# A change to a kernel

A Trainium2 kernel in Tile for eight cores. Each change is traced through the code before it is run; then its result is given, and at the end why.

## The inputs

From the reference program:

~~~python
D_MODEL = 1024
BATCH = 1
SEQ = 512
DEPTH = 2
GRID_W = 64
NA_HEADS = 8
NA_HEAD_DIM = 64
NA_WIN_ROWS = 8
NA_WIN_COLS = 16
NA_W = NA_HEADS * NA_HEAD_DIM
RET_HEADS = 4
RET_QK_DIM = 128
RET_V_DIM = 256
RET_CHUNK = 128
RET_QK_W = RET_HEADS * RET_QK_DIM
RET_V_W = RET_HEADS * RET_V_DIM
ROPE_BASE = 10000.0
IN_SIZES = (NA_W, NA_W, NA_W, RET_QK_W, RET_QK_W, RET_V_W, RET_V_W, D_MODEL, D_MODEL)
IN_SPLITS = tuple(int(s) for s in np.cumsum(IN_SIZES)[:-1])
D_IN = int(sum(IN_SIZES))
D_FF = 2816
CONV_W = 3
PLE_DIM = 256
LN_EPS = 1e-5
GN_EPS = 1e-6
DEEPNORM_ALPHA = (2.0 * DEPTH) ** 0.25
DEEPNORM_BETA = (8.0 * DEPTH) ** -0.25
kernel_name = "hybrid_na2d_retention_deepnorm_encoder"
_drawn_inputs = setup_float32
def setup_float32(seed: int = 0) -> dict:
    key = jax.random.key(0)
    ks = jax.random.split(key, 20)
    f32 = jnp.float32
    nrm = lambda k, shape: jax.random.normal(k, shape, f32)
    beta = DEEPNORM_BETA
    col_scale = np.ones((D_IN,), np.float32)
    col_scale[2 * NA_W:3 * NA_W] = beta
    v0 = 3 * NA_W + 2 * RET_QK_W
    col_scale[v0:v0 + RET_V_W] = beta
    gam = 1.0 - 2.0 ** (-5.0 - np.arange(RET_HEADS))
    base_logit = jnp.asarray(np.log(gam / (1.0 - gam)), f32)
    return {
        "x": nrm(ks[0], (BATCH, SEQ, D_MODEL)),
        "p": nrm(ks[1], (DEPTH, BATCH, SEQ, PLE_DIM)),
        "w_in": nrm(ks[2], (DEPTH, D_MODEL, D_IN)) * (D_MODEL ** -0.5) * jnp.asarray(col_scale),
        "na_rpb": 0.02 * nrm(ks[3], (DEPTH, NA_HEADS, 2 * NA_WIN_ROWS - 1, 2 * NA_WIN_COLS - 1)),
        "ret_decay_f": base_logit + 0.01 * nrm(ks[4], (DEPTH, RET_HEADS)),
        "ret_decay_b": base_logit + 0.01 * nrm(ks[5], (DEPTH, RET_HEADS)),
        "w_branch_a": nrm(ks[6], (DEPTH, NA_W, D_MODEL)) * (NA_W ** -0.5) * beta,
        "w_branch_b": nrm(ks[7], (DEPTH, RET_V_W, D_MODEL)) * (RET_V_W ** -0.5) * beta,
        "w_out": nrm(ks[8], (DEPTH, D_MODEL, D_MODEL)) * (D_MODEL ** -0.5) * beta,
        "ln1_g": 1.0 + 0.02 * nrm(ks[9], (DEPTH, D_MODEL)),
        "ln1_b": 0.02 * nrm(ks[10], (DEPTH, D_MODEL)),
        "w_up": nrm(ks[11], (DEPTH, D_MODEL, 2 * D_FF)) * (D_MODEL ** -0.5) * beta,
        "conv_w": nrm(ks[12], (DEPTH, CONV_W, 2 * D_FF)) * (CONV_W ** -0.5),
        "conv_b": 0.02 * nrm(ks[13], (DEPTH, 2 * D_FF)),
        "w_down": nrm(ks[14], (DEPTH, D_FF, D_MODEL)) * (D_FF ** -0.5) * beta,
        "w_ple_gate": nrm(ks[15], (DEPTH, D_MODEL, D_MODEL)) * (D_MODEL ** -0.5),
        "w_ple_proj": nrm(ks[16], (DEPTH, PLE_DIM, D_MODEL)) * (PLE_DIM ** -0.5) * beta,
        "ln2_g": 1.0 + 0.02 * nrm(ks[17], (DEPTH, D_MODEL)),
        "ln2_b": 0.02 * nrm(ks[18], (DEPTH, D_MODEL)),
    }
def setup_float32(seed=0):
    import zlib
    import numpy as np
    out = dict(_drawn_inputs(seed))
    spreads = {}
    factors = {'na_rpb': 54.139,
     'ret_decay_f': 22.664,
     'ret_decay_b': 22.888,
     'w_branch_a': 5.787,
     'conv_b': 8.0}
    for name, (base, spread) in spreads.items():
        noise = np.random.default_rng([zlib.crc32(name.encode()), seed]).standard_normal(out[name].shape)
        drawn = base * np.exp(spread * noise) if base else spread * noise
        out[name] = __import__('jax').numpy.asarray(drawn.astype(out[name].dtype))
    for name, factor in factors.items():
        out[name] = (out[name] * factor).astype(out[name].dtype)
    return out
def setup_inputs():
    return {k: jnp.asarray(v).astype(jnp.bfloat16) for k, v in setup_float32(0).items()}
~~~

## The kernel

This version passes the check below.

~~~python
import math
import numpy as np
import ml_dtypes
import concourse.bass as bass
import concourse.tile as tile
from concourse import mybir
BF = mybir.dt.bfloat16
F32 = mybir.dt.float32
ACT = mybir.ActivationFunctionType
ALU = mybir.AluOpType
AX = mybir.AxisListType
ET = mybir.EngineType
GROUPS = [list(range(8))]
ALPHA = (2.0 * 2) ** 0.25
FF = 352
FFC = ((0, 128), (128, 128), (256, 96))
LN_EPS, GN_EPS = 1e-5, 1e-6
NEG = -1e30
KEY0 = (0, 8, 24, 32)
LNX = "natural_log_exp_and_others"
def input_shard_spec():
    eight = ("core_a", "core_b", "hbm")
    return {
        "w_down": (None, eight, None),
        "w_ple_gate": (None, None, eight),
        "w_ple_proj": (None, None, eight),
        "na_rpb": (None, eight, None, None),
    }
def _tables():
    bf = ml_dtypes.bfloat16
    p = np.arange(128)
    ident = np.eye(128, dtype=np.float32)
    perm = (p[:, None] == (p[None, :] + 64) % 128).astype(np.float32)
    mean = np.full((128, 128), 1.0 / 256.0, np.float32)
    same = p[:, None] % 64 == p[None, :] % 64
    pair = np.where(same, 0.5, 0.0).astype(np.float32)
    diff = np.where(same, np.where(p[:, None] < 64, 0.5, -0.5), 0.0).astype(np.float32)
    inv = 10000.0 ** (-np.arange(64, dtype=np.float32) / np.float32(64))
    i = np.arange(512)
    pos = ((i // 8 % 8) * 64 + i // 64 * 8 + i % 8).astype(np.float32)
    ang = pos[None, :] * inv[p % 64][:, None]
    trig = np.stack([np.cos(ang), np.sin(ang) * np.where(p < 64, -1.0, 1.0)[:, None]], 1)
    u = np.arange(896)
    delta = (64 * (u // 8 % 8) + 8 * (u // 64) + u % 8 - 48)[None, :] - pos[:128][:, None]
    mask = np.zeros((128, 3, 32), np.float32)
    for v, t in enumerate((0, 1, 3)):
        c = (16 * t + 15 - p // 64 * 8 - p % 8)[:, None]
        kc = KEY0[t] + np.arange(32)[None, :]
        cs = np.clip(c - 8, 0, 48)
        mask[:, v, :] = np.where((kc >= cs) & (kc < cs + 16), 0.0, NEG)
    return (np.concatenate([ident, perm, mean, 8.0 * ident[::-1]], 1).astype(bf), np.concatenate([pair, diff, ident], 1), trig.astype(bf),
            delta.astype(np.float32), mask)
def kernel(tc, ins, outs):
    nc = tc.nc
    V, S, PE = nc.vector, nc.scalar, nc.tensor
    names = ("c_small", "c_pair", "c_trig", "c_delta", "c_mask")
    c_small, c_pair, c_trig, c_delta, c_mask = [
        nc.inline_tensor(a, name=n) for a, n in zip(_tables(), names)]
    dma = nc.sync.dma_start
    with tc.sbuf_pool(name="wt", bufs=1) as wp, tc.sbuf_pool(name="cst", bufs=1) as cp, \
            tc.sbuf_pool(name="act", bufs=1) as ap, tc.sbuf_pool(name="tmp", bufs=2) as tp, \
            tc.psum_pool(name="ps", bufs=8) as pp, \
            tc.manual_schedule(engines={ET.PE, ET.Activation, ET.DVE, ET.SP, ET.Pool}):
        def bank(name, shape=(128, 512), dt=F32):
            return pp.tile(list(shape), dt, name=name, tag="bank")
        S.preload_act_table_set(LNX)
        x = ins["x"]
        small = cp.tile([128, 512], BF, name="small")
        x_in = ap.tile([128, 4, 1024], BF, name="x_in", tag="r2a")
        for t in range(4):
            dma(out=x_in[:, t, :], in_=x[0, t * 128:t * 128 + 128, :])
            if t == 0:
                dma(out=small[:], in_=c_small[:, :])
        ident, perm, mean_m, flip = [small[:, i * 128:i * 128 + 128] for i in range(4)]
        pid = nc.sync.partition_id()
        head = pid // 2
        cb = cp.tile([128, 4], F32, name="cb")
        V.memset(cb[:, 0:1], LN_EPS)
        V.memset(cb[:, 1:2], GN_EPS)
        V.memset(cb[:, 2:3], -0.5 * math.log(128.0))
        W = [dict() for _ in range(2)]
        flight = []
        def hold(i, name):
            tc.add_manual_dep(i.ins, name, mybir.DependencyInfo(
                mybir.DependencyClass.Sync, mybir.DependencyReason.DATA), reason="pace loads")
        gate_on = []
        def paced(out, in_, depth=3):
            i = dma(out=out, in_=in_)
            if len(flight) >= depth:
                hold(i, flight[-depth])
            while gate_on:
                hold(i, gate_on.pop())
            flight.append(i.ins.name)
        def wtile(l, key, shape, tag=None):
            t = wp.tile(shape, BF, name=f"{key}{l}", tag=tag or f"{key}{l}")
            W[l][key] = t
            return t
        def kview(t):
            return t.rearrange("(k p) n -> p k n", p=128)
        def load_qk(l):
            wi = kview(ins["w_in"][l])
            t = wtile(l, "qk", [128, 8, 128])
            paced(t[:, :, 0:64], wi[:, :, bass.ds(pid * 64, 64)])
            paced(t[:, :, 64:128], wi[:, :, bass.ds(pid * 64 + 512, 64)])
        def load_r(l, which):
            wi = kview(ins["w_in"][l])
            if "r" not in W[l]:
                wtile(l, "r", [128, 8, 384])
            off = (head * 128 + 1536, head * 128 + 2048, pid * 128 + 3584)[which]
            paced(W[l]["r"][:, :, which * 128:which * 128 + 128], wi[:, :, bass.ds(off, 128)])
        def load_v(l):
            wi = kview(ins["w_in"][l])
            t = wtile(l, "v", [128, 8, 192])
            paced(t[:, :, 0:64], wi[:, :, bass.ds(pid * 64 + 1024, 64)])
            paced(t[:, :, 64:192], wi[:, :, bass.ds(pid * 128 + 2560, 128)])
        def load_gate(l):
            wi = kview(ins["w_in"][l])
            t = wtile(l, "gate", [128, 8, 256])
            for s in range(2):
                paced(t[:, :, s * 128:s * 128 + 128], wi[:, :, bass.ds(pid * 128 + 4608 + s * 1024, 128)])
        def load_a(l):
            t = wtile(l, "a", [128, 4, 1024], "a")
            for i in range(4):
                paced(t[:, i, :], kview(ins["w_branch_a"][l])[:, i, :])
        def load_sq(l, key, src):
            t = wtile(l, key, [128, 8, 1024], key)
            for k in range(8):
                paced(t[:, k, :], kview(ins[src][l])[:, k, :])
        def load_up(l):
            wu = kview(ins["w_up"][l])
            t = wtile(l, "up", [128, 8, 2 * FF], "up")
            for s in range(2):
                for i in range(2):
                    paced(t[:, 4 * i:4 * i + 4, s * FF:(s + 1) * FF], wu[:, 4 * i:4 * i + 4, bass.ds(pid * FF + s * 2816, FF)])
        def load_pg(l):
            t = wtile(l, "pg", [128, 8, 128])
            paced(t[:], kview(ins["w_ple_gate"][l]))
        def load_dn(l):
            t = wtile(l, "dn", [128, 3, 1024], "dn")
            for i, (o, n) in enumerate(FFC):
                paced(t[0:n, i, :], ins["w_down"][l][o:o + n, :])
        load_qk(0)
        pad = tc.dram_tile([1024], BF, name="pad")
        zero = cp.tile([1, 48], BF, name="zero")
        V.memset(zero[:], 0.0)
        dma(out=pad[16:978].rearrange("(l n) -> l n", l=2)[:, 0:465], in_=ins["na_rpb"].rearrange("l h a b -> l (h a b)"))
        pa = pad[:]
        dma(out=bass.AP(pa.tensor, pa.offset, [[1, 1], [481, 3], [1, 16]]), in_=zero[:].rearrange("p (a b) -> p a b", a=3))
        mask = cp.tile([128, 3, 32], F32, name="mask")
        dec = cp.tile([128, 2, 2], BF, name="dec")
        delta = ap.tile([128, 896], F32, name="delta", tag="r1")
        trig = cp.tile([128, 2, 512], BF, name="trig")
        pair = cp.tile([128, 384], F32, name="pair")
        xr = x[0].rearrange("(r c) f -> r c f", c=64)
        ident_f = pair[:, 256:384]
        x_own = cp.tile([128, 512], BF, name="x_own")
        load_r(0, 0)
        dma(out=mask[:], in_=c_mask[:, :, :])
        window = []
        for l in range(2):
            t = ap.tile([128, 272], BF, name=f"window{l}")
            for i in range(2):
                dma(out=t[64 * i:64 * i + 64, 0:265],
                    in_=bass.AP(pa.tensor, pa.offset + l * 481 + 8 * i, [[31, 8], [1, 8], [1, 265]]))
            window.append(t)
        dma(out=trig[:], in_=c_trig[:, :, :])
        load_r(0, 1)
        for i, nm in enumerate(("ret_decay_f", "ret_decay_b")):
            dma(out=dec[:, i, :], in_=ins[nm][:, bass.ds(head, 1)].rearrange("l o -> o l").partition_broadcast(128))
        dma(out=delta[:], in_=c_delta[:, :])
        load_v(0)
        load_r(0, 2)
        load_gate(0)
        for hf in range(2):
            dma(out=x_own[hf * 64:hf * 64 + 64, :], in_=xr[:, bass.ds(pid * 8, 8), hf * 512:hf * 512 + 512])
        dma(out=pair[:], in_=c_pair[:, :])
        load_a(0)
        grep = cp.tile([128, 4, 2, 512], BF, name="grep")
        def load_grep(i, nm):
            for hf in range(2):
                dma(out=grep[hf * 64:hf * 64 + 64, i, :, :],
                    in_=ins[nm][:, hf * 512:hf * 512 + 512].partition_broadcast(64))
        load_grep(0, "ln1_g")
        load_grep(1, "ln1_b")
        load_sq(0, "b", "w_branch_b")
        cwr = cp.tile([8, 2, FF], BF, name="cwr")
        p_in = ap.tile([128, 2, 4, 256], BF, name="p_in", tag="pin")
        wpp = cp.tile([128, 2, 2, 128], BF, name="wpp")
        def exchange(pairs, **pattern):
            with tc.collective(replica_groups=GROUPS, shared_outs=[o for o, _ in pairs], sems=len(pairs)) as cc:
                incs = [cc.remote_dma_broadcast_einops(o, i, remote_sem=s, **pattern)
                        for (o, i), s in zip(pairs, cc.sems)]
                for (o, _), s, inc in zip(pairs, cc.sems, incs):
                    cc.wait_inc(s, inc, acquire=[o])
        def warm(n):
            wb = bank("warm")
            for i in range(n):
                PE.matmul(wb[:, 0:384], ident, small[:], start=True, stop=True)
        def x_views(xT):
            views = [t[:].rearrange("p r (k t) -> p r k t", k=4) for t in xT]
            rows = [t[:].rearrange("p R (k r c) -> p k r R c", k=4, r=8) for t in xT]
            f = lambda k, a=0, n=8: views[(k % 4) // 2][:, a:a + n, (k // 4) * 2 + k % 2, :]
            f.rows = lambda k: rows[(k % 4) // 2][:, (k // 4) * 2 + k % 2, :, :, :]
            return f
        def gather_x(src):
            xo, xT = [], []
            for h in range(2):
                tr = bank("tr", (128, 2, 2, 64), BF)
                for jj in range(2):
                    j = 2 * h + jj
                    PE.transpose(tr[:, jj, :, :], src[:, j * 128:(j + 1) * 128], ident)
                t = ap.tile([128, 4, 64], BF, name=f"xo{h}", tag=f"xo{h}")
                (V.tensor_copy if h else S.copy)(
                    t[:].rearrange("p (h j) t -> p h j t", h=2), tr[:].rearrange("p j h t -> p h j t"))
                xo.append(t)
                xT.append(ap.tile([128, 8, 256], BF, name=f"xT{h}", tag=f"xT{h}"))
            exchange([(xT[h][:], xo[h][:].rearrange("p k t -> p (k t)")) for h in range(2)],
                     repeat="R p f -> S p R f")
            return x_views(xT)
        KORD = (0, 1, 4, 5, 2, 3, 6, 7)
        xT = [ap.tile([128, 8, 256], BF, name=f"xT{h}", tag=f"xT{h}") for h in range(2)]
        for t in range(4):
            for h in range(2):
                tr = bank("tr", (128, 4, 128), BF)
                for kk in range(4):
                    j = (kk // 2) * 4 + 2 * h + kk % 2
                    PE.transpose(tr[:, kk, :], x_in[:, t, j * 128:j * 128 + 128], ident)
                for i in range(2):
                    (V.tensor_copy if h else S.copy)(
                        xT[h][:].rearrange("p R (k r c) -> p k r R c", k=4, r=8)[:, :, 2 * t + i],
                        tr[:, :, 64 * i:64 * i + 64].rearrange("p k (R c) -> p k R c", R=8))
        xk = x_views(xT)
        bias_t = []
        def bias_table(l):
            be = cp.tile([128, 3, 4, 8, 8], BF, name=f"be{l}")
            wa = window[l][:]
            for v, u0 in enumerate((16, 8, 0)):
                V.tensor_tensor(
                    be[:, v], bass.AP(wa.tensor, wa.offset + u0, [wa.ap[0], [8, 4], [31, 8], [1, 8]]),
                    mask[:, v, :].rearrange("p (R c) -> p R c", R=4).unsqueeze(2).broadcast_to((128, 4, 8, 8)), op=ALU.add)
            bias_t.append(be)
        dec_t = []
        lg = cp.tile([128, 4], F32, name="lg")
        nlg = cp.tile([128, 2], F32, name="nlg")
        def decay_logs():
            sp = cp.tile([128, 4], F32, name="sp")
            decv = dec[:].rearrange("p a l -> p (a l)")
            S.activation(sp[:], decv, ACT.Abs)
            S.activation(sp[:], sp[:], ACT.Exp, scale=-1.0)
            S.activation(sp[:], sp[:], ACT.Ln, bias=1.0)
            V.tensor_scalar(lg[:], decv, 0.0, None, ALU.min)
            V.tensor_tensor(lg[:], lg[:], sp[:], op=ALU.subtract)
            V.tensor_scalar(nlg[:], lg[:, 2:4], -1.0, None, ALU.mult)
        def decay_table(l):
            t1 = ap.tile([128, 896], F32, name="t1", tag="s2a")
            V.tensor_scalar(t1[:], delta[:], 0.0, lg[:, l:l + 1], ALU.max, ALU.mult)
            t2 = ap.tile([128, 896], F32, name="t2", tag="s2b")
            V.tensor_scalar(t2[:], delta[:], 0.0, nlg[:, l:l + 1], ALU.min, ALU.mult)
            V.tensor_tensor(t1[:], t1[:], t2[:], op=ALU.add)
            dt_ = cp.tile([128, 896], BF, name=f"dt{l}")
            S.activation(dt_[:], t1[:], ACT.Exp, bias=cb[:, 2:3])
            dec_t.append(dt_)
        cw = cp.tile([128, 3, 2, 8], F32, name="cw")
        def conv_table():
            cwp = bank("cwp", (128, 3, 2, 8), BF)
            for i, (o, n) in enumerate(FFC):
                for s in range(2):
                    PE.transpose(cwp[0:n, i, s, :], cwr[:, s, o:o + n], ident[0:8, 0:8])
            for i, (o, n) in enumerate(FFC):
                V.tensor_copy(cw[0:n, i, :, :], cwp[0:n, i, :, :])
        ppT = []
        def ple_table(l):
            pt = ap.tile([128, 2, 512], BF, name=f"pt{l}", tag="hg")
            for kk in range(2):
                tb = bank("tb", (128, 4, 128), BF)
                for t in range(4):
                    PE.transpose(tb[:, t, :], p_in[:, l, t, kk * 128:kk * 128 + 128], ident)
                S.copy(pt[:, kk, :], tb[:].rearrange("p t n -> p (t n)"))
            pb = bank("pb")
            for kk in range(2):
                PE.matmul(pb[:], wpp[:, l, kk, :], pt[:, kk, :], start=(kk == 0), stop=(kk == 1))
            pr = cp.tile([128, 512], F32, name=f"pr{l}")
            S.mul(pr[:].rearrange("p (R r c) -> p r R c", R=8, c=8), pb[:].rearrange("p (r R c) -> p r R c", R=8, c=8), 0.5)
            ppT.append(pr)
        def tok(t):
            return t.rearrange("p (s t) -> p s t", s=8)
        def residual(zs):
            lo = 0
            for z in zs:
                n = z.shape[1]
                PE.matmul(z[:], ident_f, xa[:, lo:lo + n], start=True, stop=False, skip_group_check=True)
                lo += n
        def layer_norm(zs, ln, l, last):
            sv = bank("sv", (128, 2))
            PE.matmul(sv[:, 0:1], pair[:, 0:128], cb[:, 0:1], start=True, stop=False, skip_group_check=True)
            st = tp.tile([128, len(zs), 6], F32, name="st")
            cols, lo = [], 0
            for i, z in enumerate(zs):
                V.bn_stats(st[:, i, :], z[:])
                cols.append(slice(lo, lo + z.shape[1]))
                lo += z.shape[1]
            mv = tp.tile([128, 2], F32, name="mv")
            V.bn_aggr(mv[:], st[:].rearrange("p a b -> p (a b)"))
            sm_ = bank("sm_", (128, 1))
            PE.matmul(sv[:, 1:2], pair[:, 128:256], mv[:, 0:1], start=True, stop=True, skip_group_check=True)
            PE.matmul(sv[:, 0:1], pair[:, 0:128], mv[:, 1:2], start=False, stop=True, skip_group_check=True)
            PE.matmul(sm_[:], pair[:, 0:128], mv[:, 0:1], start=True, stop=True)
            rs = tp.tile([128, 2], F32, name="rs")
            S.activation(rs[:, 0:1], sv[:, 1:2], ACT.Square)
            S.activation(rs[:, 1:2], sv[:, 0:1], ACT.Ln, bias=rs[:, 0:1])
            S.activation(rs[:, 0:1], rs[:, 1:2], ACT.Exp, scale=-0.5)
            rs = rs[:, 0:1]
            mm = tp.tile([128, 1], F32, name="mm")
            V.tensor_copy(mm[:], sm_[:])
            g, b = grep[:, ln * 2, l, :], grep[:, ln * 2 + 1, l, :]
            t = tp.tile([128, 512], F32, name="t", bufs=1)
            for z, c in zip(zs, cols):
                V.scalar_tensor_tensor(t[:, c], z[:], mm[:], g[:, c], ALU.subtract, ALU.mult)
            y = tp.tile([128, 512], BF, name="y", bufs=1)
            for c in (slice(0, 256), slice(256, 512)):
                V.scalar_tensor_tensor(y[:, c], t[:, c], rs, b[:, c], ALU.mult, ALU.add)
            if last:
                return y
            xk = gather_x(y)
            nxa = ap.tile([128, 512], F32, name="xa", tag="xa", bufs=2)
            V.scalar_tensor_tensor(t[:], t[:], rs, b, ALU.mult, ALU.add)
            V.tensor_scalar(nxa[:], t[:], ALPHA, None, ALU.mult)
            return xk, nxa
        bias_table(0)
        send1 = ap.tile([128, 8, 192], BF, name="send1")
        V.memset(send1[64:128, :, 128:192], 0.0)
        for l in range(2):
            w = W[l]
            pT = ap.tile([128, 2, 4, 128], BF, name="pT")
            sd = ap.tile([128, 4, 512], BF, name="sd")
            at = ap.tile([128, 4608], BF, name="at", tag="r2a")
            rbs = [at[:, 512 * i:512 * i + 512] for i in range(2)]
            ros = [at[:, 1024 + 512 * i:1536 + 512 * i] for i in range(2)]
            qT, kT = at[0:64, 2048:2560], at[0:64, 2560:3072]
            vs = at[:, 3072:3840].rearrange("p (t n) -> p t n", t=4)
            vs2 = at[:, 3840:4032].rearrange("p (t n) -> p t n", t=3)
            flight_pe = []
            def proj(wt, lo):
                b_ = bank("proj")
                for i, k in enumerate(KORD):
                    mmi = PE.matmul(b_[:], wt[:, k, lo:lo + 128], xk(k), start=(i == 0), stop=(i == 7))
                flight_pe.append(mmi.ins.name)
                return b_
            def scores(g):
                sc = bank("sc", (128, 2, 256))
                for i in range(2):
                    t = 2 * g + i
                    PE.matmul(sc[:, i, :], qT[:, t * 128:t * 128 + 128], kT[:, KEY0[t] * 8:KEY0[t] * 8 + 256],
                              start=True, stop=False)
                    PE.matmul(sc[:, i, :], flip, bias_t[l][:, (0, 1, 1, 2)[t]].rearrange("p a b c -> p (a b c)"), start=False, stop=True)
                return sc
            smx = {}
            def softmax_a(g, sc):
                mx = tp.tile([128, 2], F32, name="mx", bufs=2)
                V.tensor_reduce(mx[:], sc[:], AX.X, ALU.max)
                V.tensor_scalar(mx[:], mx[:], -0.125, None, ALU.mult)
                pe = tp.tile([128, 2, 256], BF, name="pe", bufs=2)
                sm = tp.tile([128, 2], F32, name="sm", bufs=2)
                for i in range(2):
                    S.activation(pe[:, i, :], sc[:, i, :], ACT.Exp, bias=mx[:, i:i + 1], scale=0.125,
                                 accum_out=sm[:, i:i + 1])
                smx[g] = (pe, sm)
            def softmax_b(g):
                pe, sm = smx[g]
                V.reciprocal(sm[:], sm[:])
                for i in range(2):
                    V.tensor_scalar(pe[:, i, :], pe[:, i, :], sm[:, i:i + 1], None, ALU.mult)
            def rotate_b(i):
                rr = bank("rr")
                PE.matmul(rr[:], perm, rbs[i], start=True, stop=True)
                t1 = tp.tile([128, 512], BF, name="rt1", bufs=1)
                V.tensor_tensor(t1[:], rbs[i], trig[:, 0, :], op=ALU.mult)
                t2 = tp.tile([128, 512], BF, name="rt2", bufs=1)
                V.tensor_tensor(t2[:], rr[:], trig[:, 1, :], op=ALU.mult)
                V.tensor_tensor(ros[i], t1[:], t2[:], op=ALU.add)
            qkp = proj(w["qk"], 0)
            if l == 1:
                gate_on.append(flight_pe[-1])
                load_sq(1, "o", "w_out")
                load_up(1)
                load_dn(1)
            S.copy(qT, qkp[0:64, :])
            V.tensor_copy(kT, qkp[64:128, :])
            rq = proj(w["r"], 0)
            S.copy(rbs[0], rq[:])
            softmax_a(0, scores(0))
            if l == 0:
                decay_logs()
            rk = proj(w["r"], 128)
            rotate_b(0)
            S.copy(rbs[1], rk[:])
            softmax_a(1, scores(1))
            softmax_b(0)
            for t in range(4):
                vp = bank("vp", (128, 192))
                for i, k in enumerate(KORD):
                    for e in range(2):
                        PE.matmul(vp[e * 64:e * 64 + 64, :], xk(k, 2 * t + e, 1), w["v"][:, k, :],
                                  start=(i == 0), stop=(i == 7))
                if t == 0:
                    rotate_b(1)
                S.copy(vs[:, t, :], vp[:])
                if l == 0 and t == 0:
                    decay_table(0)
            softmax_b(1)
            for e in range(2):
                V.tensor_copy(vs2[e * 64:e * 64 + 64, :, :], vs[64 - e * 64:128 - e * 64, e:e + 3, 0:64])
            spp = []
            for j in range(4):
                sp_ = bank("sp_")
                PE.matmul(sp_[:], ros[1][:, j * 128:j * 128 + 128], ros[0], start=True, stop=True)
                V.tensor_tensor(sd[:, j, :], sp_[:], dec_t[l][:, 384 - 128 * j:896 - 128 * j], op=ALU.mult)
            for g in range(2):
                tb = bank("ptb", (128, 4, 128), BF)
                for i in range(4):
                    PE.transpose(tb[:, i, :], smx[g][0][:, i // 2, (i % 2) * 128:(i % 2) * 128 + 128], ident)
                (S.copy if g else V.tensor_copy)(pT[:, g, :, :], tb[:])
            gp = proj(w["r"], 256)
            th = tp.tile([128, 512], F32, name="th", tag="ct0")
            S.activation(th[:], gp[:], ACT.Exp, scale=-1.0)
            S.activation(th[:], th[:], ACT.Ln, bias=1.0)
            S.activation(th[:], th[:], ACT.Exp, scale=-1.0)
            V.tensor_tensor(send1[:, :, 64:128], tok(gp[:]), tok(th[:]), op=ALU.mult)
            yap = bank("yap", (64, 512))
            for t in range(4):
                va = (vs[:, 0:2, 0:64], vs2[:, 0:2, :], vs2[:, 1:3, :], vs[:, 2:4, 0:64])[t]
                for kk in range(2):
                    PE.matmul(yap[:, t * 128:t * 128 + 128], va[:, kk, :], pT[:, t // 2, 2 * (t % 2) + kk, :],
                              start=(kk == 0), stop=(kk == 1))
            V.tensor_copy(send1[0:64, :, 128:192], tok(yap[:]))
            op_ = bank("op_")
            for j in range(4):
                PE.matmul(op_[:], vs[:, j, 64:192], sd[:, j, :], start=(j == 0), stop=(j == 3))
            S.copy(send1[:, :, 0:64], tok(op_[:]))
            r1 = ap.tile([128, 8, 192], BF, name="r1", tag="r1")
            exchange([(r1[:], send1[:])], rearrange="R p S f -> S p R f")
            if l == 0:
                xa = ap.tile([128, 512], F32, name="xa", tag="xa", bufs=2)
                V.tensor_scalar(xa[:], x_own[:], ALPHA, None, ALU.mult)
                decay_table(1)
            sendg = ap.tile([128, 8, 128], BF, name="sendg")
            rg = ap.tile([128, 8, 128], BF, name="rg")
            o, sg = r1[:, :, 0:64], r1[:, :, 64:128]
            gs = bank("gs", (128, 4, 64))
            def sigmoid(s, gb):
                e = tp.tile([128, 512], F32, name="ge", tag=f"ct{s}")
                S.activation(e[:], gb[:], ACT.Exp, scale=-1.0)
                S.activation(e[:], e[:], ACT.Ln, bias=1.0)
                S.activation(sendg[:, :, s * 64:s * 64 + 64], tok(e[:]), ACT.Exp, scale=-1.0)
            sigmoid(0, proj(w["gate"], 0))
            ya2 = ap.tile([128, 4, 64], BF, name="ya2")
            S.copy(ya2[0:64, :, :], r1[0:64, 0::2, 128:192])
            S.copy(ya2[64:128, :, :], r1[0:64, 1::2, 128:192])
            g1 = bank("proj")
            for i, k in enumerate(KORD):
                if i == 4:
                    for e in range(2):
                        PE.matmul(gs[:], mean_m, o[:, e::2, :], start=(e == 0), stop=(e == 1))
                mmi = PE.matmul(g1[:], w["gate"][:, k, 128:256], xk(k), start=(i == 0), stop=(i == 7))
                if i == 0 and l == 0:
                    gate_on.append(mmi.ins.name)
                    load_sq(0, "o", "w_out")
                    load_up(0)
                    for s in range(2):
                        for ll in range(2):
                            dma(out=cwr[ll * 3:ll * 3 + 3, s, :], in_=ins["conv_w"][ll][:, bass.ds(pid * FF + s * 2816, FF)])
                        dma(out=cwr[6:8, s, :], in_=ins["conv_b"][:, bass.ds(pid * FF + s * 2816, FF)])
                    for ll in range(2):
                        dma(out=p_in[:, ll, :, :], in_=ins["p"][ll, 0].rearrange("(t p) n -> p t n", p=128))
                        dma(out=wpp[:, ll, :, :], in_=kview(ins["w_ple_proj"][ll]))
                    load_pg(0)
                    load_grep(2, "ln2_g")
                    load_grep(3, "ln2_b")
                    load_dn(0)
            oc = tp.tile([128, 8, 64], BF, name="oc", bufs=1)
            osq = tp.tile([128, 8, 64], BF, name="osq", bufs=1)
            for e in range(2):
                V.tensor_tensor(oc[:, e::2, :], o[:, e::2, :], gs[:], op=ALU.subtract)
                V.tensor_tensor(osq[:, e::2, :], oc[:, e::2, :], oc[:, e::2, :], op=ALU.mult)
            ab = bank("ab", (128, 8, 64))
            for j in range(8):
                for r in range(4):
                    PE.matmul(ab[:, j, :], w["a"][:, r, j * 128:j * 128 + 128], ya2[:, r, :],
                              start=(r == 0), stop=(r == 3))
            gv = bank("gv", (128, 4, 64))
            for e in range(2):
                PE.matmul(gv[:], mean_m, osq[:, e::2, :], start=(e == 0), stop=(e == 1))
            rst = tp.tile([128, 4, 64], F32, name="rst", bufs=1)
            S.activation(rst[:], gv[:], ACT.Ln, bias=cb[:, 1:2])
            S.activation(rst[:], rst[:], ACT.Exp, scale=-0.5)
            sigmoid(1, g1)
            exchange([(rg[:], sendg[:])], rearrange="R p S f -> S p R f")
            yps = [bank("yp", (128, 256)) for _ in range(2)]
            residual(yps)
            yb = tp.tile([128, 8, 64], BF, name="yb", bufs=1)
            V.tensor_tensor(oc[:], oc[:], sg, op=ALU.mult)
            for e in range(2):
                V.tensor_tensor(yb[:, e::2, :], oc[:, e::2, :], rst[:], op=ALU.mult)
            m_a = tp.tile([128, 8, 64], BF, name="m_a", bufs=1)
            V.tensor_tensor(m_a[:], ab[:], rg[:, :, 0:64], op=ALU.mult)
            mg = tp.tile([128, 8, 64], BF, name="mg", bufs=1)
            for q in range(2):
                bb = bank("bb", (128, 4, 64))
                for j in range(4):
                    for r in (0, 2, 4, 6, 1, 3, 5, 7):
                        PE.matmul(bb[:, j, :], w["b"][:, r, (4 * q + j) * 128:(4 * q + j) * 128 + 128], yb[:, r, :],
                                  start=(r == 0), stop=(r == 7))
                qs = slice(4 * q, 4 * q + 4)
                V.tensor_tensor(mg[:, qs, :], bb[:], rg[:, qs, 64:128], op=ALU.mult)
                V.tensor_tensor(mg[:, qs, :], mg[:, qs, :], m_a[:, qs, :], op=ALU.add)
            for pc in range(2):
                for k in range(8):
                    for hf in range(2):
                        c0 = hf * 512 + pc * 256
                        PE.matmul(yps[pc][hf * 64:hf * 64 + 64, :], mg[:, k, :], w["o"][:, k, c0:c0 + 256],
                                  start=False, stop=(k == 7), skip_group_check=True)
            xk, xa = layer_norm(yps, 0, l, False)
            S.preload_act_table(ACT.Gelu_apprx_tanh)
            if l == 0:
                conv_table()
                ple_table(0)
                ple_table(1)
            hg = ap.tile([128, 3, 512], BF, name="hg", tag="hg")
            def conv(up, i, s, n):
                c = cw[0:n, i, s, :]
                t = tp.tile([128, 512], F32, name="ct", tag=f"ct{s}")
                S.activation(t[0:n, :], up[0:n, :], ACT.Identity, bias=c[:, 6 + l:7 + l], scale=c[:, l * 3 + 1:l * 3 + 2])
                V.scalar_tensor_tensor(t[0:n, 1:512], up[0:n, 0:511], c[:, l * 3:l * 3 + 1], t[0:n, 1:512], ALU.mult, ALU.add)
                V.scalar_tensor_tensor(t[0:n, 0:511], up[0:n, 1:512], c[:, l * 3 + 2:l * 3 + 3], t[0:n, 0:511], ALU.mult, ALU.add)
                return t
            for i, (o_, n) in enumerate(FFC):
                ups = [bank("up"), bank("up")]
                order = [(s, k) for s in range(2) for k in KORD]
                if i == 0:
                    order = [(s, k) for g in range(2) for s in range(2) for k in KORD[4 * g:4 * g + 4]]
                for s, k in order:
                    mmi = PE.matmul(ups[s][0:n, :], w["up"][:, k, s * FF + o_:s * FF + o_ + n], xk.rows(k),
                                    start=(k == 0), stop=(k == 7))
                    if l == 0 and i == 0 and not gate_on and len(W[1]) == 0:
                        gate_on.append(mmi.ins.name)
                        load_qk(1)
                        for which in range(2):
                            load_r(1, which)
                        load_v(1)
                        load_r(1, 2)
                        load_gate(1)
                        load_a(1)
                        load_sq(1, "b", "w_branch_b")
                        load_pg(1)
                ta = conv(ups[0], i, 0, n)
                ga = tp.tile([128, 512], BF, name="ga")
                tb_ = conv(ups[1], i, 1, n)
                S.activation(ga[0:n, :], ta[0:n, :], ACT.Gelu_apprx_tanh)
                rc = "p (r R c) -> p r R c"
                V.tensor_tensor(hg[0:n, i, :].rearrange("p (R r c) -> p r R c", R=8, c=8),
                                ga[0:n, :].rearrange(rc, R=8, c=8), tb_[0:n, :].rearrange(rc, R=8, c=8), op=ALU.mult)
            pgp = proj(w["pg"], 0)
            pth = tp.tile([128, 512], F32, name="pth", tag="ct0")
            S.activation(pth[:], pgp[:], ACT.Tanh, scale=0.5)
            sa = ap.tile([128, 8, 320], BF, name="sa", tag="s2a")
            sb_ = ap.tile([128, 8, 256], BF, name="sb_", tag="s2b")
            V.scalar_tensor_tensor(sa[:, :, 256:320], tok(pth[:]), 1.0, tok(ppT[l][:]), ALU.add, ALU.mult)
            r2 = [ap.tile([128, 8, 320], BF, name="r2a", tag="r2a"), ap.tile([128, 8, 256], BF, name="r2b", tag="r2b")]
            for pc, dst in enumerate((sa, sb_)):
                for s in range(8):
                    dp = bank("dp", (128, 256))
                    for i, (o_, n) in enumerate(FFC):
                        for hf in range(2):
                            c0 = hf * 512 + pc * 256
                            PE.matmul(dp[hf * 64:hf * 64 + 64, :], hg[0:n, i, s * 64:s * 64 + 64],
                                      w["dn"][0:n, i, c0:c0 + 256], start=(i == 0), stop=(i == 2))
                    (S.copy if s % 2 else V.tensor_copy)(dst[:, s, 0:256], dp[:])
            zps = [bank("zp", (128, 256)) for _ in range(2)]
            residual(zps)
            S.preload_act_table_set(LNX)
            if l == 0:
                bias_table(1)
            exchange([(r2[0][:], sa[:]), (r2[1][:], sb_[:])], rearrange="R p S f -> S p R f")
            for pc in range(2):
                zp = zps[pc]
                for r in range(8):
                    PE.matmul(zp[:], ident, r2[pc][:, r, 0:256], start=False, stop=False, skip_group_check=True)
                for cc in range(2):
                    for hf in range(2):
                        r = hf * 4 + pc * 2 + cc
                        PE.matmul(zp[hf * 64:hf * 64 + 64, cc * 128:cc * 128 + 128], r2[0][:, r, 256:320], ident,
                                  start=False, stop=True, skip_group_check=True)
            if l == 0:
                xk, xa = layer_norm(zps, 1, l, False)
            else:
                y = layer_norm(zps, 1, l, True)
                got = tc.dram_tile([8, 64, 2, 512], BF, name="got")
                exchange([(got[:, :, :, :], y[:].rearrange_multi_partition("(h t) f -> h t f", h=2))],
                         repeat="R h t f -> S R t h f")
                dst = outs[0][0].rearrange("(r R c) f -> r R (c f)", R=8, c=8)
                src = got.rearrange("R (r c) h f -> r R (c h f)", c=8)
                for i in range(2):
                    dma(out=dst[4 * i:4 * i + 4], in_=src[4 * i:4 * i + 4])
~~~

## The check

Each version is built for the chip and then run in the instruction-level simulator with its race detector on. The run must end, and the outputs must be finite and agree with the reference within bounds. A version can fail by a data race, a semaphore race, a deadlock, NaN or inf, wrong values, a read of memory that it has not written, or a refusal by the build. The simulator fills memory that was never written with NaN and refuses most reads of bytes that still belong to an earlier tile. Tile gives a tile its slot at its first write; tiles of one tag take their slots in the order in which the code first writes them, while other ready work may be reordered; a deadlock over slots is found when the kernel is built.

## Change 1, to the kernel above

~~~diff
--- before.py
+++ after.py
@@ -18,6 +18,7 @@
 NEG = -1e30
 KEY0 = (0, 8, 24, 32)
 LNX = "natural_log_exp_and_others"
+EXT = "exp_and_others"
 def input_shard_spec():
     eight = ("core_a", "core_b", "hbm")
     return {
@@ -48,8 +49,8 @@
         kc = KEY0[t] + np.arange(32)[None, :]
         cs = np.clip(c - 8, 0, 48)
         mask[:, v, :] = np.where((kc >= cs) & (kc < cs + 16), 0.0, NEG)
-    return (np.concatenate([ident, perm, mean, 8.0 * ident[::-1]], 1).astype(bf), np.concatenate([pair, diff, ident], 1), trig.astype(bf),
-            delta.astype(np.float32), mask)
+    return (np.concatenate([ident, perm, mean, 8.0 * ident[::-1]], 1).astype(bf), np.concatenate([pair, diff], 1).astype(bf),
+            trig.astype(bf), delta.astype(np.float16), mask)
 def kernel(tc, ins, outs):
     nc = tc.nc
     V, S, PE = nc.vector, nc.scalar, nc.tensor
@@ -78,6 +79,7 @@
         V.memset(cb[:, 0:1], LN_EPS)
         V.memset(cb[:, 1:2], GN_EPS)
         V.memset(cb[:, 2:3], -0.5 * math.log(128.0))
+        V.memset(cb[:, 3:4], -math.log(2.0))
         W = [dict() for _ in range(2)]
         flight = []
         def hold(i, name):
@@ -116,8 +118,7 @@
         def load_gate(l):
             wi = kview(ins["w_in"][l])
             t = wtile(l, "gate", [128, 8, 256])
-            for s in range(2):
-                paced(t[:, :, s * 128:s * 128 + 128], wi[:, :, bass.ds(pid * 128 + 4608 + s * 1024, 128)])
+            paced(t[:], wi[:, :, bass.ds(pid * 256 + 4608, 256)])
         def load_a(l):
             t = wtile(l, "a", [128, 4, 1024], "a")
             for i in range(4):
@@ -148,50 +149,55 @@
         dma(out=bass.AP(pa.tensor, pa.offset, [[1, 1], [481, 3], [1, 16]]), in_=zero[:].rearrange("p (a b) -> p a b", a=3))
         mask = cp.tile([128, 3, 32], F32, name="mask")
         dec = cp.tile([128, 2, 2], BF, name="dec")
-        delta = ap.tile([128, 896], F32, name="delta", tag="r1")
+        delta = ap.tile([128, 896], mybir.dt.float16, name="delta", tag="r1")
         trig = cp.tile([128, 2, 512], BF, name="trig")
         pair = cp.tile([128, 384], F32, name="pair")
         xr = x[0].rearrange("(r c) f -> r c f", c=64)
         ident_f = pair[:, 256:384]
+        pairb = cp.tile([128, 256], BF, name="pairb")
         x_own = cp.tile([128, 512], BF, name="x_own")
         load_r(0, 0)
         dma(out=mask[:], in_=c_mask[:, :, :])
         window = []
-        for l in range(2):
+        def load_window(l):
             t = ap.tile([128, 272], BF, name=f"window{l}")
             for i in range(2):
                 dma(out=t[64 * i:64 * i + 64, 0:265],
                     in_=bass.AP(pa.tensor, pa.offset + l * 481 + 8 * i, [[31, 8], [1, 8], [1, 265]]))
             window.append(t)
+        load_window(0)
+        load_r(0, 1)
         dma(out=trig[:], in_=c_trig[:, :, :])
-        load_r(0, 1)
         for i, nm in enumerate(("ret_decay_f", "ret_decay_b")):
             dma(out=dec[:, i, :], in_=ins[nm][:, bass.ds(head, 1)].rearrange("l o -> o l").partition_broadcast(128))
+        load_v(0)
         dma(out=delta[:], in_=c_delta[:, :])
-        load_v(0)
         load_r(0, 2)
         load_gate(0)
         for hf in range(2):
             dma(out=x_own[hf * 64:hf * 64 + 64, :], in_=xr[:, bass.ds(pid * 8, 8), hf * 512:hf * 512 + 512])
-        dma(out=pair[:], in_=c_pair[:, :])
+        dma(out=pairb[:], in_=c_pair[:, :])
         load_a(0)
         grep = cp.tile([128, 4, 2, 512], BF, name="grep")
-        def load_grep(i, nm):
-            for hf in range(2):
-                dma(out=grep[hf * 64:hf * 64 + 64, i, :, :],
-                    in_=ins[nm][:, hf * 512:hf * 512 + 512].partition_broadcast(64))
-        load_grep(0, "ln1_g")
-        load_grep(1, "ln1_b")
+        def load_grep(ln, l):
+            for i, nm in enumerate((f"ln{ln}_g", f"ln{ln}_b")):
+                for hf in range(2):
+                    dma(out=grep[hf * 64:hf * 64 + 64, 2 * (ln - 1) + i, l, :],
+                        in_=ins[nm][l:l + 1, hf * 512:hf * 512 + 512].partition_broadcast(64))
         load_sq(0, "b", "w_branch_b")
         cwr = cp.tile([8, 2, FF], BF, name="cwr")
         p_in = ap.tile([128, 2, 4, 256], BF, name="p_in", tag="pin")
         wpp = cp.tile([128, 2, 2, 128], BF, name="wpp")
+        def load_p(l):
+            dma(out=p_in[:, l, :, :], in_=ins["p"][l, 0].rearrange("(t p) n -> p t n", p=128))
+            dma(out=wpp[:, l, :, :], in_=kview(ins["w_ple_proj"][l]))
         def exchange(pairs, **pattern):
-            with tc.collective(replica_groups=GROUPS, shared_outs=[o for o, _ in pairs], sems=len(pairs)) as cc:
-                incs = [cc.remote_dma_broadcast_einops(o, i, remote_sem=s, **pattern)
-                        for (o, i), s in zip(pairs, cc.sems)]
-                for (o, _), s, inc in zip(pairs, cc.sems, incs):
-                    cc.wait_inc(s, inc, acquire=[o])
+            with tc.collective(replica_groups=GROUPS, shared_outs=[p[-1] if len(p) > 2 else p[0] for p in pairs],
+                               sems=len(pairs)) as cc:
+                incs = [cc.remote_dma_broadcast_einops(p[0], p[1], remote_sem=s, **pattern)
+                        for p, s in zip(pairs, cc.sems)]
+                for p, s, inc in zip(pairs, cc.sems, incs):
+                    cc.wait_inc(s, inc, acquire=[p[-1] if len(p) > 2 else p[0]])
         def warm(n):
             wb = bank("warm")
             for i in range(n):
@@ -248,6 +254,7 @@
             S.activation(sp[:], decv, ACT.Abs)
             S.activation(sp[:], sp[:], ACT.Exp, scale=-1.0)
             S.activation(sp[:], sp[:], ACT.Ln, bias=1.0)
+            S.preload_act_table_set(EXT)
             V.tensor_scalar(lg[:], decv, 0.0, None, ALU.min)
             V.tensor_tensor(lg[:], lg[:], sp[:], op=ALU.subtract)
             V.tensor_scalar(nlg[:], lg[:, 2:4], -1.0, None, ALU.mult)
@@ -303,8 +310,8 @@
             V.bn_aggr(mv[:], st[:].rearrange("p a b -> p (a b)"))
             sm_ = bank("sm_", (128, 1))
             PE.matmul(sv[:, 1:2], pair[:, 128:256], mv[:, 0:1], start=True, stop=True, skip_group_check=True)
+            PE.matmul(sm_[:], pair[:, 0:128], mv[:, 0:1], start=True, stop=True)
             PE.matmul(sv[:, 0:1], pair[:, 0:128], mv[:, 1:2], start=False, stop=True, skip_group_check=True)
-            PE.matmul(sm_[:], pair[:, 0:128], mv[:, 0:1], start=True, stop=True)
             rs = tp.tile([128, 2], F32, name="rs")
             S.activation(rs[:, 0:1], sv[:, 1:2], ACT.Square)
             S.activation(rs[:, 1:2], sv[:, 0:1], ACT.Ln, bias=rs[:, 0:1])
@@ -381,9 +388,13 @@
             qkp = proj(w["qk"], 0)
             if l == 1:
                 gate_on.append(flight_pe[-1])
+                load_sq(1, "b", "w_branch_b")
                 load_sq(1, "o", "w_out")
+                load_grep(1, 1)
                 load_up(1)
+                load_pg(1)
                 load_dn(1)
+                load_grep(2, 1)
             S.copy(qT, qkp[0:64, :])
             V.tensor_copy(kT, qkp[64:128, :])
             rq = proj(w["r"], 0)
@@ -422,10 +433,8 @@
                 (S.copy if g else V.tensor_copy)(pT[:, g, :, :], tb[:])
             gp = proj(w["r"], 256)
             th = tp.tile([128, 512], F32, name="th", tag="ct0")
-            S.activation(th[:], gp[:], ACT.Exp, scale=-1.0)
-            S.activation(th[:], th[:], ACT.Ln, bias=1.0)
-            S.activation(th[:], th[:], ACT.Exp, scale=-1.0)
-            V.tensor_tensor(send1[:, :, 64:128], tok(gp[:]), tok(th[:]), op=ALU.mult)
+            S.activation(th[:], gp[:], ACT.Tanh, scale=0.5)
+            V.scalar_tensor_tensor(send1[:, :, 64:128], tok(th[:]), 1.0, tok(gp[:]), ALU.add, ALU.mult)
             yap = bank("yap", (64, 512))
             for t in range(4):
                 va = (vs[:, 0:2, 0:64], vs2[:, 0:2, :], vs2[:, 1:3, :], vs[:, 2:4, 0:64])[t]
@@ -442,6 +451,8 @@
             if l == 0:
                 xa = ap.tile([128, 512], F32, name="xa", tag="xa", bufs=2)
                 V.tensor_scalar(xa[:], x_own[:], ALPHA, None, ALU.mult)
+                V.tensor_copy(pair[:, 0:256], pairb[:])
+                V.tensor_copy(ident_f, ident)
                 decay_table(1)
             sendg = ap.tile([128, 8, 128], BF, name="sendg")
             rg = ap.tile([128, 8, 128], BF, name="rg")
@@ -449,10 +460,11 @@
             gs = bank("gs", (128, 4, 64))
             def sigmoid(s, gb):
                 e = tp.tile([128, 512], F32, name="ge", tag=f"ct{s}")
-                S.activation(e[:], gb[:], ACT.Exp, scale=-1.0)
-                S.activation(e[:], e[:], ACT.Ln, bias=1.0)
-                S.activation(sendg[:, :, s * 64:s * 64 + 64], tok(e[:]), ACT.Exp, scale=-1.0)
-            sigmoid(0, proj(w["gate"], 0))
+                S.activation(e[:], gb[:], ACT.Tanh, scale=0.5)
+                return e
+            def sigmoid_b(s, e):
+                V.tensor_scalar(sendg[:, :, s * 64:s * 64 + 64], tok(e[:]), 0.5, 0.5, ALU.mult, ALU.add)
+            sigmoid_b(0, sigmoid(0, proj(w["gate"], 0)))
             ya2 = ap.tile([128, 4, 64], BF, name="ya2")
             S.copy(ya2[0:64, :, :], r1[0:64, 0::2, 128:192])
             S.copy(ya2[64:128, :, :], r1[0:64, 1::2, 128:192])
@@ -465,23 +477,24 @@
                 if i == 0 and l == 0:
                     gate_on.append(mmi.ins.name)
                     load_sq(0, "o", "w_out")
+                    load_grep(1, 0)
                     load_up(0)
                     for s in range(2):
                         for ll in range(2):
                             dma(out=cwr[ll * 3:ll * 3 + 3, s, :], in_=ins["conv_w"][ll][:, bass.ds(pid * FF + s * 2816, FF)])
                         dma(out=cwr[6:8, s, :], in_=ins["conv_b"][:, bass.ds(pid * FF + s * 2816, FF)])
-                    for ll in range(2):
-                        dma(out=p_in[:, ll, :, :], in_=ins["p"][ll, 0].rearrange("(t p) n -> p t n", p=128))
-                        dma(out=wpp[:, ll, :, :], in_=kview(ins["w_ple_proj"][ll]))
+                    load_p(0)
                     load_pg(0)
-                    load_grep(2, "ln2_g")
-                    load_grep(3, "ln2_b")
-                    load_dn(0)
+            e1 = sigmoid(1, g1)
+            S.preload_act_table_set(LNX)
             oc = tp.tile([128, 8, 64], BF, name="oc", bufs=1)
             osq = tp.tile([128, 8, 64], BF, name="osq", bufs=1)
             for e in range(2):
                 V.tensor_tensor(oc[:, e::2, :], o[:, e::2, :], gs[:], op=ALU.subtract)
                 V.tensor_tensor(osq[:, e::2, :], oc[:, e::2, :], oc[:, e::2, :], op=ALU.mult)
+            sigmoid_b(1, e1)
+            exchange([(rg[:], sendg[:])], rearrange="R p S f -> S p R f")
+            gate_a, gate_b = [rg[:, 4 * i:4 * i + 4, :].rearrange("p R (s t) -> p (R s) t", s=2) for i in range(2)]
             ab = bank("ab", (128, 8, 64))
             for j in range(8):
                 for r in range(4):
@@ -492,9 +505,7 @@
                 PE.matmul(gv[:], mean_m, osq[:, e::2, :], start=(e == 0), stop=(e == 1))
             rst = tp.tile([128, 4, 64], F32, name="rst", bufs=1)
             S.activation(rst[:], gv[:], ACT.Ln, bias=cb[:, 1:2])
-            S.activation(rst[:], rst[:], ACT.Exp, scale=-0.5)
-            sigmoid(1, g1)
-            exchange([(rg[:], sendg[:])], rearrange="R p S f -> S p R f")
+            S.activation(rst[:], rst[:], ACT.Exp, scale=-0.5, bias=cb[:, 3:4])
             yps = [bank("yp", (128, 256)) for _ in range(2)]
             residual(yps)
             yb = tp.tile([128, 8, 64], BF, name="yb", bufs=1)
@@ -502,7 +513,7 @@
             for e in range(2):
                 V.tensor_tensor(yb[:, e::2, :], oc[:, e::2, :], rst[:], op=ALU.mult)
             m_a = tp.tile([128, 8, 64], BF, name="m_a", bufs=1)
-            V.tensor_tensor(m_a[:], ab[:], rg[:, :, 0:64], op=ALU.mult)
+            V.tensor_tensor(m_a[:], ab[:], gate_a, op=ALU.mult)
             mg = tp.tile([128, 8, 64], BF, name="mg", bufs=1)
             for q in range(2):
                 bb = bank("bb", (128, 4, 64))
@@ -511,7 +522,7 @@
                         PE.matmul(bb[:, j, :], w["b"][:, r, (4 * q + j) * 128:(4 * q + j) * 128 + 128], yb[:, r, :],
                                   start=(r == 0), stop=(r == 7))
                 qs = slice(4 * q, 4 * q + 4)
-                V.tensor_tensor(mg[:, qs, :], bb[:], rg[:, qs, 64:128], op=ALU.mult)
+                V.tensor_tensor(mg[:, qs, :], bb[:], gate_b[:, qs, :], op=ALU.mult)
                 V.tensor_tensor(mg[:, qs, :], mg[:, qs, :], m_a[:, qs, :], op=ALU.add)
             for pc in range(2):
                 for k in range(8):
@@ -524,7 +535,6 @@
             if l == 0:
                 conv_table()
                 ple_table(0)
-                ple_table(1)
             hg = ap.tile([128, 3, 512], BF, name="hg", tag="hg")
             def conv(up, i, s, n):
                 c = cw[0:n, i, s, :]
@@ -543,6 +553,10 @@
                                     start=(k == 0), stop=(k == 7))
                     if l == 0 and i == 0 and not gate_on and len(W[1]) == 0:
                         gate_on.append(mmi.ins.name)
+                        load_dn(0)
+                        load_grep(2, 0)
+                        load_window(1)
+                        load_p(1)
                         load_qk(1)
                         for which in range(2):
                             load_r(1, which)
@@ -550,8 +564,6 @@
                         load_r(1, 2)
                         load_gate(1)
                         load_a(1)
-                        load_sq(1, "b", "w_branch_b")
-                        load_pg(1)
                 ta = conv(ups[0], i, 0, n)
                 ga = tp.tile([128, 512], BF, name="ga")
                 tb_ = conv(ups[1], i, 1, n)
@@ -592,12 +604,13 @@
                                   start=False, stop=True, skip_group_check=True)
             if l == 0:
                 xk, xa = layer_norm(zps, 1, l, False)
+                S.preload_act_table_set(EXT)
+                ple_table(1)
             else:
                 y = layer_norm(zps, 1, l, True)
-                got = tc.dram_tile([8, 64, 2, 512], BF, name="got")
-                exchange([(got[:, :, :, :], y[:].rearrange_multi_partition("(h t) f -> h t f", h=2))],
-                         repeat="R h t f -> S R t h f")
-                dst = outs[0][0].rearrange("(r R c) f -> r R (c f)", R=8, c=8)
-                src = got.rearrange("R (r c) h f -> r R (c h f)", c=8)
-                for i in range(2):
-                    dma(out=dst[4 * i:4 * i + 4], in_=src[4 * i:4 * i + 4])
+                ro = [wp.tile([64, 8, 512], BF, name=f"ro{hf}", tag="bo"[hf]) for hf in range(2)]
+                exchange([(ro[hf][:], y[hf * 64:hf * 64 + 64, :]) for hf in range(2)],
+                         repeat="R (r c) f -> S (R c) r f", sizes={"c": 8})
+                dst = outs[0][0].rearrange("(r q) f -> q r f", q=64)
+                for hf in range(2):
+                    dma(out=dst[:, :, hf * 512:hf * 512 + 512], in_=ro[hf][:])
~~~

### Trace

1. The hunks in order:
 - EXT: a table-set name.
 - `_tables`: c_pair becomes [128,256] bf16, delta becomes fp16.
 - cb[:,3:4] gets -ln 2.
 - load_gate: one 256-column slice per core.
 - delta tile fp16 (tag r1); new tile pairb; load_window split, window1 later; trig, v and delta loads reordered.
 - load_grep per layer; load_p; exchange accepts an optional third member.
 - decay_logs: preload EXT.
 - layer_norm: two PE matmuls swapped.
 - l == 1 loads: b, o, grep, up, pg, dn, grep.
 - silu by Tanh; pair filled by Vector copies.
 - sigmoid split into Tanh and an affine; gate exchange moved earlier; gate_a and gate_b views; rst bias.
 - ple_table(1) moved to the end of layer 0; load_dn(0) and others moved into the first up loop.
 - Final gather into ro[0], ro[1] (wp tags b and o) instead of DRAM.

2. Tables. pair and diff hold 0, 0.5 and -0.5, exact in bf16. delta spans integers: the largest column term is 448+104+7-48 = 511 and pos[:128] reaches 64+448... With i to 127, pos = (i//8%8)*64 + i//64*8 + i%8 is at most 463, so |delta| is at most 48+463 = 511. fp16 holds integers to 2048 exactly.

3. Who writes pair before its first read? `V.tensor_copy(pair[:, 0:256], pairb[:])` and `V.tensor_copy(ident_f, ident)` cover columns 0:384 in layer 0. The first reader is `residual(yps)`, later in the same layer. pairb is loaded before load_a(0), and its SP queue holds only on earlier loads. All bytes are covered.

4. Gate columns. The sizes before the gates sum to 1536+1024+1024+1024 = 4608. Core R takes 256R..256R+255 of the 2048 gate columns. Half s is chunk 2R+s: core 0 has 0 and 1, core 3 has 6 and 7, core 7 has 14 and 15. `gate_a` takes R = 0..3 as "p (R s) t", strides 128 and 64, which merge to one step of 64: chunks 0..7. `gate_b` gives 8..15. `m_a` and `mg[:, qs, :]` use matching chunk indices. The mapping is right.

5. Arithmetic. (tanh(g/2)+1)·g is 2·silu(g). The factor 2 enters sg, then oc·sg, then yb = oc·rst. rst is now exp(-0.5·ln(var+eps) - ln 2), half of the old one, as the Trainium skill ("ScalarE: Activation LUTs") gives func(scale·in + bias). They cancel. The sigmoid 0.5·tanh + 0.5 is also right. `V.scalar_tensor_tensor(send1..., tok(th[:]), 1.0, tok(gp[:]), ...)` has one PSUM input, which is legal.

6. Activation sets. Does any function run against a set that lacks it? After EXT come Exp, Tanh, copies and decay_table's Exp; exp and tanh share that set by the same page. LNX is preloaded after `e1` and before rst's Ln. Gelu is loaded after layer norm, LNX before the second norm, and EXT for layer 1. decay_logs' Ln precedes its EXT preload. No function is stranded.

7. layer_norm swap. sm_ is its own bank. sv keeps the relation: `start=True` on column 1, later `start=False` on column 0. The second start clears the bank's bits, so column 0 overwrites, as in the order before the swap; the operands of that sequence are untouched. The result does not move.

8. Moved loads. The order in the first up iteration is gate, load_dn(0), load_grep(2,0), load_window(1), load_p(1), load_qk(1). Is gate_on empty there? load_sq(0,"o") popped the earlier gate, and W[1] is empty, so the block runs once. dn0 precedes the dp matmuls, grep the second norm, window1 bias_table(1), p_in[:,1] ple_table(1). grep(1,0) is loaded before the first norm, with indices 0 and 1 matching ln = 0; grep(2,·) gives 2 and 3. The [1,512] broadcast to a [64,512] destination has the same form as dec's [1,2] to [128,2].

9. Does a load wait on something behind it? load_a(1) needs ab's layer-0 matmuls, already earlier. In layer 1 the gate is the qk projection, whose weights precede it on SP. b1 needs layer 0's bb matmuls, o1 the yps matmuls, up and dn layer 0's readers. All lie earlier. The hg tag runs pt0, hg0, pt1, hg1, each released by finished readers, and ppT[1] exists before layer 1 reads it. No cycle appears.

10. sendg and the exchange. sigmoid_b(0) and sigmoid_b(1) write all 128 columns before the exchange is issued. e comes from tags ct0 and ct1 with two slots. ab's PE work needs w["a"] and ya2, not rg; m_a reads gate_a after the acquire. Vector waits only on ScalarE and PE producers that do not need later Vector work.

11. delta and r1. decay_table(1) still reads delta in code after r1's exchange is written down. Tile's release of delta depends on every accessor, so r1's arrival waits on it; the added Vector copies ahead need only loads already issued. Space: the r1 slot falls from 3584 to 3072 bytes while pairb adds 512, a net of zero; ro is 8192 bytes in 16384-byte slots.

12. Final gather. y partition hf·64 + r·8 + c holds row r, column 8R+c. The destination is ro[hf][8R+c, r, f]; `dst` "(r q) f -> q r f" gives token 64r+q, q = 8R+c, so the values map correctly. Coverage: R = 0..7, c = 0..7 gives partitions 0..63, r = 0..7, all 512 columns. Tag order is b0, b1, ro0 and o0, o1, ro1. shared_outs names each ro, so a peer's write is tied to the slot being free here, as it was for r2a over `at`.

13. Does the pattern step partitions in a later dimension? One side must: source partition 8r+c against destination partition 8R+c with r in the free dimension. The Trainium skill ("DMA: Bandwidth & Descriptors") says an SBUF-side pattern with partitions in a later dimension mis-addresses, except a destination walked by a shape register. The helper receives the grouping "(r c)" and `sizes` explicitly, and could emit one transfer per r with eight partitions each. Its lowering is not printed, so no failure follows.

14. Weighing. No missing writer, lost wait, wrong index or slot cycle is found. The riskiest new access is the remote write into ro; `shared_outs` with `cc.wait_inc(... acquire=...)` orders it, and the index mapping in step 12 closes its values. The remaining doubt is the partition-splitting einops. The forecast is that the version passes.

Verdict before the run: it passes the check (chance of passing: 73 in 100).

### Result

The version passed the check.

## Why change 1 passed

A near version read memory that it had not written, or went out of bounds:

~~~text
concourse.bass_interp.WorkerFailure: Worker process crashed during simulation: 1 (exit code 1), 2 (exit code 1), 3 (exit code 1), 4 (exit code 1), 5 (exit code 1), 6 (exit code 1), 7 (exit code 1), 8 (exit code 1)
Worker 1 raised RuntimeError: Attempt to read data for sbuf tensor wpp_180 (id: 27) accessed memory that's uninitialized
(The other workers' errors are in this exception's `raised`, and on stderr.)
~~~

From that version to this one:

~~~diff
--- before.py
+++ after.py
@@ -394,5 +394,4 @@
                 load_up(1)
                 load_pg(1)
-                load_p(1)
                 load_dn(1)
                 load_grep(2, 1)
@@ -558,4 +557,5 @@
                         load_grep(2, 0)
                         load_window(1)
+                        load_p(1)
                         load_qk(1)
                         for which in range(2):
~~~

The place that could most easily have broken is the layer-1 half of `p_in` and `wpp`. The change replaces the loop over both layers by `load_p(l)` and moves `ple_table(1)` to the end of layer 0, after `xk, xa = layer_norm(zps, 1, l, False)`. That table reads `p_in[:, l, t, ...]` in its transposes and `wpp[:, l, kk, :]` in its matmul, with l = 1.

What keeps it right is `load_p(1)` in the first `up` loop of layer 0, between `load_window(1)` and `load_qk(1)`. It stands in the program before the read, so the dependency tracking has a writer for the matmul to wait on.

The near version put `load_p(1)` under `if l == 1:`, after `load_pg(1)`. That code is traced only after layer 0's body, so the read had no earlier writer. The message fits: `wpp_180` was read while uninitialized. The reading instruction is not named, but the code reads `wpp` only in the `pb` matmul of `ple_table`, and `load_p(0)` is traced before `ple_table(0)`, so the read is in `ple_table(1)`. The rule, from the code and the message, is that a read waits only for writes traced before it; a later load leaves it unwritten bytes.

On a chip. No chip run of this version is shown, and a pass in the simulator leaves that open.

The trace in hindsight. Step 8 decided it: it places "p_in[:,1]" before `ple_table(1)`, though it does not name `wpp`, which the same `load_p(1)` fills.

Step 2's bound, "so |delta| is at most 48+463 = 511", is true. pos[:128] has i//64 of 0 or 1, so it reaches 7·64 + 8 + 7 = 463. The column term runs from -48 to 448 + 104 + 7 - 48 = 511, so delta runs from -48 - 463 = -511 to 511. The sum shown covers the negative end, and the step's column term of 511 covers the positive one. The step's "reaches 64+448" is false, and its next sentence corrects it: the value is 463.

Step 10 is false in "Vector waits only on ScalarE and PE producers": `oc` reads `o`, a view of `r1`, and `m_a` reads `gate_a`, a view of `rg`, and both buffers are filled by exchanges.

The result settles, for the simulator, step 13's doubt about the unprinted einops lowering, on which the trace left the case open.

To carry over. When a load is split by layer and its consumer is moved, check for every tile the load fills, here both `p_in` and `wpp`, that the write for that layer index is traced before the moved read.
